# A change to a kernel

A Trainium2 kernel in Tile. Each change is traced through the code before it is run; then its result is given, and at the end why.

## The inputs

From the reference program:

~~~python
D_MODEL = 1024
BATCH = 1
SEQ = 1024
DEPTH = 1
ATT_HEADS = 8
ATT_HEAD_DIM = D_MODEL // ATT_HEADS // 2
ATT_V_DIM = 2 * ATT_HEAD_DIM
ATT_WIDTH = ATT_HEADS * ATT_V_DIM
Q_BLOCK = 128
SSM_WIDTH = D_MODEL // 2
SSM_GROUP = 16
SSM_GROUPS = SSM_WIDTH // SSM_GROUP
SSM_STATE = 64
DT_MIN = 1e-3
DT_MAX = 1e-1
N_BRANCHES = 2
SPLIT_SIZES = [ATT_WIDTH] * 4 + [SSM_WIDTH] * 2 + [D_MODEL] * N_BRANCHES
IN_WIDTH = sum(SPLIT_SIZES)
EPS = 1e-5
kernel_name = 'hybrid_diffattn_s5_gated_block'
_first_inputs = setup_inputs
_narrow_inputs = setup_inputs
~~~

The reference program's inputs, by name, type and shape:

~~~text
x: float32 [1, 1024, 1024]
norm_g: float32 [1, 1024]
w_in: float32 [1, 1024, 7168]
lambda_q1: float32 [1, 64]
lambda_k1: float32 [1, 64]
lambda_q2: float32 [1, 64]
lambda_k2: float32 [1, 64]
subln_g: float32 [1, 128]
w_o_att: float32 [1, 1024, 1024]
ssm_lambda_re: float32 [1, 32, 64]
ssm_lambda_im: float32 [1, 32, 64]
ssm_log_dt: float32 [1, 32]
ssm_b_re: float32 [1, 32, 64, 16]
ssm_b_im: float32 [1, 32, 64, 16]
ssm_c_re: float32 [1, 32, 16, 64]
ssm_c_im: float32 [1, 32, 16, 64]
ssm_d: float32 [1, 32, 16]
w_glu: float32 [1, 512, 512]
b_glu: float32 [1, 512]
w_o_ssm: float32 [1, 512, 1024]
w_out: float32 [1, 1024, 1024]
final_g: float32 [1024]
~~~

## The kernel

This version passes the check below. Parts that the changes do not touch are left out, as marked.

~~~python
import math
from contextlib import ExitStack
import concourse.bass as bass
import concourse.tile as tile
from concourse import mybir
from concourse._compat import with_exitstack
from concourse.masks import make_identity
F32 = mybir.dt.float32
F32R = mybir.dt.float32r
I32 = mybir.dt.int32
AF = mybir.ActivationFunctionType
ALU = mybir.AluOpType
PSUM = bass.MemoryType.PSUM
BIG = 3.0e38
EPS = 1e-5
@with_exitstack
def kernel_body(
    ctx: ExitStack,
    tc: tile.TileContext,
    x: bass.AP,
    norm_g: bass.AP,
    w_in: bass.AP,
# ... lines 23 to 43 left out
):
    nc = tc.nc
    dbg = dbg or {}
    stop = dbg.get("stop", 99)
    D = x.shape[2]
    S = x.shape[1]
    H = 8
    NT = S // 128
# ... lines 52 to 55 left out
    def dump(name, ap):
        if name in dbg:
            nc.sync.dma_start(out=dbg[name], in_=ap)
    const = ctx.enter_context(tc.tile_pool(name="const", bufs=1))
    wst = ctx.enter_context(tc.tile_pool(name="wst", bufs=2))
    psP = ctx.enter_context(tc.tile_pool(name="psP", bufs=2, space=PSUM))
    pctx = ExitStack()
    psS = pctx.enter_context(tc.tile_pool(name="psS", bufs=3, space=PSUM))
    psT = pctx.enter_context(tc.tile_pool(name="psT", bufs=2, space=PSUM))
    psO = pctx.enter_context(tc.tile_pool(name="psO", bufs=1, space=PSUM))
    atp = ctx.enter_context(tc.tile_pool(name="atp", bufs=1, side="right"))
    drm = ctx.enter_context(tc.tile_pool(name="drm", bufs=1, space=bass.MemoryType.DRAM))
    def a4(name, shape=(128, S), dt=F32):
        return atp.tile(list(shape), dt, tag="a4", name=name, bufs=8)
    hctx = ExitStack()
    htp = hctx.enter_context(tc.tile_pool(name="htp", bufs=1, side="right"))
    ident = const.tile([128, 128], F32, name="ident")
    make_identity(nc, ident)
    mhalf = const.tile([128, 4], F32, name="mhalf")
    nc.gpsimd.memset(mhalf, -0.5)
    def rsqrt(dst, m):
        nc.gpsimd.tensor_tensor(out=dst, in0=m, in1=mhalf[:, 0:dst.shape[-1]], op=ALU.pow)
    def exp_exact(base, dst, src, n):
        def tl(k, dt=F32):
            a = base[:, 32 * "xnrpai".index(k):32 * "xnrpai".index(k) + n]
            return a if dt == F32 else a.bitcast(dt)
        v = nc.vector
        xs = tl("x")
# ... lines 84 to 86 left out
        MAG = 12582912.0
# ... lines 88 to 120 left out
    gcol = const.tile([128, 1], F32, name="gcol")
    gp = const.tile([128, 1], F32, name="gp")
    neglam = const.tile([128, 1], F32, name="neglam")
    hTh = htp.tile([128, 8, S], F32R, name="hTh")
    hTl = htp.tile([128, 8, S], F32R, name="hTl")
    raw0 = {}
    warm = const.tile([128, 1], F32, name="warm")
# ... lines 128 to 132 left out
    def raw(k):
        rpools.append(rpools.pop(0))
        return rpools[-1].tile([128, 8, 128], F32, name="wr", bufs=1).rearrange("p k c -> p (k c)").rearrange("p (k c) -> p k c", k=k)
    def wpool():
        wcount[0] += 1
        return wpools[wcount[0] % len(wpools)]
    def load_w0(wap, c0, K=8):
        wr = raw(8)[:, :K]
        nc.sync.dma_start(out=wr, in_=wap[:, c0:c0 + 128].rearrange("(k p) c -> p k c", p=128))
        return wr
    def load_w(wap, c0, K=8, tiles=None, wr=None):
        wp = wpool()
        wh, wl = tiles or (wp.tile([128, 8, 128], F32R, name="wh"), wp.tile([128, 8, 128], F32R, name="wl"))
        wh, wl = wh[:, :K], wl[:, :K]
        if wr is None:
            wr = load_w0(wap, c0, K)
        nc.scalar.activation(out=wh, in_=wr, func=AF.Copy)
        nc.gpsimd.tensor_tensor(out=wl, in0=wr, in1=wh.bitcast(F32), op=ALU.subtract)
        return wh, wl
    v = nc.vector
    gp_ = nc.gpsimd
    class Fill:
        def __init__(self):
            self.units = []
            self.gen = None
        def add(self, load, halves, K=8, rhs=lambda: (hTh, hTl)):
            self.units.append([load, halves, K, rhs, 0, None])
        def load(self, j, s):
            if j < len(self.units):
                u = self.units[j]
                while u[4] <= s:
                    u[5] = u[0](u[4], u[5])
                    u[4] += 1
        def run(self):
            j = 0
            while True:
# ... lines 169 to 174 left out
                for n, (q, b, done) in enumerate(halves):
                    ps = psP.tile([128, 512], F32, tag="P", name="pp")
                    wh, wl = w[q] if isinstance(w, list) else w
                    sl = slice(b * 512, (b + 1) * 512)
                    for k in range(K):
# ... lines 180 to 187 left out
        def __call__(self, n=10 ** 9):
            if self.gen is None:
                self.gen = self.run()
            for _ in range(n):
                if not next(self.gen):
                    return
    F = Fill()
    def unit(c0, done, halves=(0, 1), load=None):
        def ld(s, wr):
            return load_w(w_in2, c0, wr=wr) if s else load_w0(w_in2, c0)
        F.add(load or ld, [(0, b, done) for b in halves])
    def hs_(b):
        return slice(b * 512, (b + 1) * 512)
    ga = []
    def ga_unit(m):
        t = []
        def done(b, ps):
            if b == 0:
                t.append(a4("ga"))
            nc.scalar.activation(out=t[0][:, hs_(b)], in_=ps, func=AF.Tanh, scale=0.5)
            if b == 1:
                ga.append(t[0])
        unit(5120 + m * 128, done)
    uTs = {}
    def u_unit(m, al):
        def done(b, ps):
            if b == 0:
                uTs[m] = al("uT")
            nc.scalar.activation(out=uTs[m][:, hs_(b)], in_=ps, func=AF.Copy)
        unit(4096 + m * 128, done)
    def tt(eng, o, a, b, op):
        eng.tensor_tensor(out=o, in0=a, in1=b, op=op)
    SG = const.tile([128, 1], F32, name="SG")
    v.memset(SG[0:64], 1.0)
    v.memset(SG[64:128], -1.0)
    PR = const.tile([128, 32, 9], F32, name="PR")
    PI = const.tile([128, 32, 9], F32, name="PI")
    r8 = const.tile([128, 32], F32, name="r8")
    cr = const.tile([128, 32], F32, name="cr")
    ci = const.tile([128, 32], F32, name="ci")
    FC = const.tile([128, 32, 16], F32, name="FC")
    FS = const.tile([128, 32, 16], F32, name="FS")
    GC = const.tile([128, 32, 8], F32, name="GC")
    GS = const.tile([128, 32, 8], F32, name="GS")
    def params():
        s1, s2 = a4("scr"), a4("scr")
        at = [256]
        def st(n=32):
            at[0] += n
            return s2[:, at[0] - n:at[0]]
        def blk(k):
            t = s1[:, 256 * k:256 * k + 256] if k < 4 else s2[:, 0:256]
            return t.rearrange("p (a b) -> p a b", b=32)
        A, AL, NN, HS, HC = (blk(k) for k in range(5))
# ... lines 242 to 265 left out
        pt = psT.tile([128, 4, 128], F32, tag="T", name="ptl")
# ... lines 267 to 280 left out
        MAG = 12582912.0
        C1, C2 = 6.28125, 0.0019340515136718750
        C3 = 2.0 * math.pi - C1 - C2
        IT = 1.0 / (2.0 * math.pi)
# ... lines 285 to 294 left out
        for k in range(8):
            f = 1.0 if k == 0 else float(2 ** (k + 2))
            v.tensor_scalar(out=A[:, k, :], in0=thi, scalar1=f, scalar2=None, op0=ALU.mult)
            yield
# ... lines 299 to 314 left out
        SN = NN
# ... lines 316 to 329 left out
        CO = HC
# ... lines 331 to 364 left out
        tt(v, PI[:, :, 1], mag, SN[:, 0, :], ALU.mult)
        yield
        for k in range(2, 9):
            tt(v, t1, PR[:, :, k - 1], PR[:, :, 1], ALU.mult)
            yield
            tt(v, t2, PI[:, :, k - 1], PI[:, :, 1], ALU.mult)
            yield
            tt(v, PR[:, :, k], t1, t2, ALU.subtract)
            yield
            tt(v, t1, PR[:, :, k - 1], PI[:, :, 1], ALU.mult)
            yield
            tt(v, t2, PI[:, :, k - 1], PR[:, :, 1], ALU.mult)
            yield
            tt(v, PI[:, :, k], t1, t2, ALU.add)
            yield
        tt(v, r8, mag, mag, ALU.mult)
        yield
        for _ in range(2):
            tt(v, r8, r8, r8, ALU.mult)
            yield
        v.tensor_scalar(out=nre, in0=PR[:, :, 1], scalar1=-1.0, scalar2=None, op0=ALU.add)
        yield
        tt(v, t1, lre, lre, ALU.mult)
        yield
        tt(v, t2, lim, lim, ALU.mult)
        yield
        tt(v, t1, t1, t2, ALU.add)
        yield
        v.reciprocal(out=rden, in_=t1)
        yield
        tt(v, t1, nre, lre, ALU.mult)
        yield
        tt(v, t2, PI[:, :, 1], lim, ALU.mult)
        yield
        tt(v, t1, t1, t2, ALU.add)
        yield
        tt(v, cr, t1, rden, ALU.mult)
        yield
        tt(v, t1, PI[:, :, 1], lre, ALU.mult)
        yield
        tt(v, t2, nre, lim, ALU.mult)
        yield
        tt(v, t1, t1, t2, ALU.subtract)
        yield
        tt(v, ci, t1, rden, ALU.mult)
        yield
        v.tensor_scalar(out=ci, in0=ci, scalar1=SG, scalar2=-1.0, op0=ALU.mult, op1=ALU.mult)
        yield
    aD = drm.tile([H, 128, S], F32, name="aD")
    with ExitStack() as hs:
        ctx.enter_context(tc.manual_schedule(engines={getattr(mybir.EngineType, n) for n in ['PE', 'DVE']}))
        mctx0 = tc.manual_schedule(engines={mybir.EngineType.Activation, mybir.EngineType.Pool})
        mctx0.__enter__()
        hp = hs.enter_context(tc.tile_pool(name="hp", bufs=1))
        tn = hs.enter_context(tc.tile_pool(name="tn", bufs=3))
        E = hp.tile([128, S], F32, name="E")
        QL0 = hp.tile([128, S], F32R, name="QL0")
        QL1 = a4("QL1", dt=F32R)
        Q0 = hp.tile([128, S], F32R, name="QH0")
        Q1 = hp.tile([128, S], F32R, name="QH1")
        sz = hp.tile([128, S], F32, name="sz")
        vT = hp.tile([128, S], F32, name="vT")
        lo, hi = slice(0, 64), slice(64, 128)
        def d4(name, shape=(128, S), dt=F32):
            return hp.tile(list(shape), dt, tag="d4", name=name, bufs=4)
        hd = [dict() for _ in range(H + 1)]
        def z_unit(h):
            d = hd[h]
            def done(b, ps):
                sl = hs_(b)
                nc.scalar.activation(out=sz[:, sl], in_=ps, func=AF.Tanh, scale=0.5)
                nc.vector.scalar_tensor_tensor(out=sz[:, sl], in0=sz[:, sl], scalar=1.0, in1=ps, op0=ALU.add, op1=ALU.mult)
            unit(3072 + h * 128, done)
        def v_unit(h, **kw):
            d = hd[h]
            def done(b, ps):
                nc.scalar.activation(out=vT[:, hs_(b)], in_=ps, func=AF.Copy)
            unit(2048 + h * 128, done, **kw)
        def v_tr(h, b):
            d = hd[h]
            if b == 0:
                d["vh"] = hp.tile([128, 8, 128], F32R, name="vh")
                d["vl"] = hp.tile([128, 8, 128], F32R, name="vl")
            if True:
                pt = psT.tile([128, 4, 128], F32, tag="T", name="ptv")
                for j in range(4):
                    nc.tensor.transpose(pt[:, j, :], vT[:, (4 * b + j) * 128:(4 * b + j + 1) * 128], ident)
                s4 = slice(4 * b, 4 * b + 4)
                nc.scalar.activation(out=d["vh"][:, s4, :], in_=pt, func=AF.Copy)
                nc.vector.tensor_tensor(out=d["vl"][:, s4, :], in0=pt, in1=d["vh"][:, s4, :].bitcast(F32), op=ALU.subtract)
        def k_unit(h, **kw):
            d = hd[h]
            def done(b, ps):
                if b == 0:
                    d["K0"] = hp.tile([128, S], F32R, name="K0", bufs=2)
                    d["K1"] = hp.tile([128, S], F32R, name="K1", bufs=2)
                sl, K0, K1 = hs_(b), d["K0"], d["K1"]
                nc.scalar.activation(out=K0[lo, sl], in_=ps[lo], func=AF.Copy)
                nc.scalar.activation(out=K1[hi, sl], in_=ps[hi], func=AF.Copy)
                nc.vector.tensor_tensor(out=K0[hi, sl], in0=ps[lo], in1=K0[lo, sl].bitcast(F32), op=ALU.subtract)
                nc.vector.tensor_tensor(out=K1[lo, sl], in0=ps[hi], in1=K1[hi, sl].bitcast(F32), op=ALU.subtract)
            unit(1024 + h * 128, done, **kw)
        def q_unit(h, **kw):
            d = hd[h]
            def done(b, ps):
                sl = hs_(b)
                nc.scalar.activation(out=Q0[lo, sl], in_=ps[lo], func=AF.Copy, scale=-0.125 * 2 ** (h + 1))
                nc.sync.dma_start(out=Q0[hi, sl].bitcast(F32), in_=Q0[lo, sl].bitcast(F32))
                nc.scalar.activation(out=Q1[hi, sl], in_=ps[hi], func=AF.Copy, scale=-0.125 * 2 ** (h + 1))
                nc.sync.dma_start(out=Q1[lo, sl].bitcast(F32), in_=Q1[hi, sl].bitcast(F32))
                nc.vector.scalar_tensor_tensor(out=QL0[lo, sl], in0=ps[lo], scalar=-0.125 * 2 ** (h + 1), in1=Q0[lo, sl].bitcast(F32), op0=ALU.mult, op1=ALU.subtract)
                nc.vector.scalar_tensor_tensor(out=QL1[hi, sl], in0=ps[hi], scalar=-0.125 * 2 ** (h + 1), in1=Q1[hi, sl].bitcast(F32), op0=ALU.mult, op1=ALU.subtract)
            unit(h * 128, done, **kw)
        def stage_a(h, i, c):
            d = hd[h]
            K = (i + 1) * 128
            qs = slice(i * 128, (i + 1) * 128)
            if i % 4 == 0 and c == 0:
                d["zz"] = d.get("zz", []) + [tn.tile([128, 4], F32, name="zz4")]
            QH, QL, KK = ((Q0, QL0, d["K0"]), (Q1, QL1, d["K1"]))[c]
            t = hp.tile([128, S], F32, name=f"t{c}", bufs=2 - c)
            mns = []
            for k0 in range(0, K, 512):
                k1 = min(K, k0 + 512)
                ps = psS.tile([128, 512], F32, tag="S", name="ps")[:, 0:k1 - k0]
                nc.tensor.matmul(ps, QH[:, qs], KK[:, k0:k1], start=True, stop=False)
                nc.tensor.matmul(ps, QL[:, qs], KK[:, k0:k1], start=False, stop=True)
                mn = tn.tile([128, 1], F32, name=f"mn{c}")
                nc.vector.tensor_tensor_reduce(out=t[:, k0:k1], in0=ps, in1=E[:, S - K + k0:S - K + k1], op0=ALU.add, op1=ALU.min,
                                               scale=0.5 ** (h + 1), scalar=mns[0] if mns else BIG, accum_out=mn)
                mns.append(mn)
            mn = mns[-1]
            z = d["zz"][i // 4][:, i % 4:i % 4 + 1] if c == 0 else tn.tile([128, 1], F32, name="z1")
            nc.scalar.activation(out=t[:, :K], in_=t[:, :K], func=AF.Exp, scale=-1.0, bias=mn, accum_out=z)
            if c == 0:
                d["a", i] = t, z
                return
            d["c", i] = zip(d.pop(("a", i)), (t, z))
        def stage_c(h, i):
            d = hd[h]
            K = (i + 1) * 128
            P, Z = d.pop(("c", i))
            rz = tn.tile([128, 1], F32, name="rz")
            nc.vector.reciprocal(out=rz, in_=Z[1])
            cf = tn.tile([128, 1], F32, name="cf")
            nc.vector.scalar_tensor_tensor(out=cf, in0=Z[0], scalar=neglam, in1=rz, op0=ALU.mult, op1=ALU.mult)
            nc.vector.scalar_tensor_tensor(out=P[0][:, :K], in0=P[1][:, :K], scalar=cf, in1=P[0][:, :K], op0=ALU.mult, op1=ALU.add)
            d["pd", i] = P[0]
        def stage_b(h, i):
            d = hd[h]
            pd = d.pop(("pd", i))
            if i % 2 == 0:
                al = d4 if i % 4 == 0 else a4
                d["dT"] = [tuple(al(n, (128, 4, 2, 128), F32R) for n in ("dTh", "dTl")) for b in range(1 + i // 4)]
            for b in range((i + 4) // 4):
                n = min(4, i + 1 - 4 * b)
                pt = psT.tile([128, 4, 128], F32, tag="T", name="ptd")
                for k in range(n):
                    kk = 4 * b + k
                    nc.tensor.transpose(pt[:, k, :], pd[:, kk * 128:(kk + 1) * 128], ident)
                dTh, dTl = (t[:, 0:n, i % 2, :] for t in d["dT"][b])
                nc.scalar.activation(out=dTh, in_=pt[:, :n, :], func=AF.Copy)
                nc.vector.tensor_tensor(out=dTl, in0=pt[:, :n, :], in1=dTh.bitcast(F32), op=ALU.subtract)
        def stage_v(h, i):
            d = hd[h]
            if i % 2 == 1:
                p = i // 2
                if p % 2 == 0:
                    d["po"] = psO.tile([128, 4, 128], F32, tag="O", name="po")
                po = d["po"]
                c0 = 2 * (p % 2)
                for kk in range(i + 1):
                    j0 = 0 if kk < i else 1
                    dTh, dTl = (t[:, kk % 4, j0:2, :] for t in d["dT"][kk // 4])
                    o = po[:, c0 + j0:c0 + 2, :]
                    nc.tensor.matmul(o, d["vh"][:, kk, :], dTh, start=(kk == 0), stop=False)
                    nc.tensor.matmul(o, d["vl"][:, kk, :], dTh, start=False, stop=False)
                    nc.tensor.matmul(o, d["vh"][:, kk, :], dTl, start=False, stop=(kk == i))
        def stage_o(h, g):
            d = hd[h]
            os_ = hp.tile([128, 4, 128], F32, name="os")
            nc.scalar.activation(out=os_, in_=d["po"], func=AF.Copy)
            d["os"] = os_
        def stage_o1(h, g):
            d = hd[h]
            os_ = d["os"]
            pt = psT.tile([128, 4, 128], F32, tag="T", name="pto")
            for j in range(4):
                nc.tensor.transpose(pt[:, j, :], os_[:, j, :], ident)
            on = hp.tile([128, 4, 128], F32, name="on")
            nc.scalar.activation(out=on, in_=pt, func=AF.Copy)
            ss4 = tn.tile([128, 4], F32, name="ss4")
            for j in range(4):
                nc.scalar.activation(out=os_[:, j, :], in_=pt[:, j, :], func=AF.Square, accum_out=ss4[:, j:j + 1])
            d["o1"] = ss4, on
        def stage_o2(h, g):
            d = hd[h]
            ss4, on = d["o1"]
            zz4 = d["zz"][g]
            m4 = tn.tile([128, 4], F32, name="m4")
            v.scalar_tensor_tensor(out=m4, in0=zz4, scalar=EPS, in1=zz4, op0=ALU.mult, op1=ALU.mult)
            v.scalar_tensor_tensor(out=m4, in0=ss4, scalar=1.0 / 128, in1=m4, op0=ALU.mult, op1=ALU.add)
            r4 = tn.tile([128, 4], F32, name="r4")
            rsqrt(r4, m4)
            for j in range(4):
                nc.gpsimd.tensor_scalar(out=on[:, j, :], in0=on[:, j, :], scalar1=r4[:, j:j + 1], scalar2=None, op0=ALU.mult)
            d["on"] = on
        def stage_o3(h, g):
            d = hd[h]
            on = d["on"]
            pt = psT.tile([128, 4, 128], F32, tag="T", name="ptn")
            for j in range(4):
                nc.tensor.transpose(pt[:, j, :], on[:, j, :], ident)
            sl = hs_(g)
            if g == 0:
                d["aT"] = a4("aT")
            nc.vector.scalar_tensor_tensor(out=d["aT"][:, sl], in0=pt.rearrange("p a b -> p (a b)"), scalar=gp, in1=sz[:, sl],
                                           op0=ALU.mult, op1=ALU.mult)
            nc.sync.dma_start(out=aD[h, :, sl], in_=d["aT"][:, sl])
        pre = [d4(n, (128, 8, 128), F32R) for n in ("dTh", "dTl")]
        w0 = {}
        def first(n, fn, c0, tiles=None):
            def load(s, wr):
                if n not in w0:
                    if not s:
                        return raw0[n]
                    w0[n] = load_w(w_in2, c0, tiles=tiles, wr=wr)
                return w0[n]
            return load
        l0 = [(k_unit, first("k", k_unit, 1024)), (q_unit, first("q", q_unit, 0)), (v_unit, first("v", v_unit, 2048, pre))]
        for b in range(2):
            for fn, load in l0:
                fn(0, halves=(b,), load=load)
        z_unit(0)
        for h in range(H):
            if h + 1 < H:
                k_unit(h + 1)
                v_unit(h + 1)
            else:
                ga_unit(0)
                ga_unit(1)
            if h > 0:
                z_unit(h)
            if h + 1 < H:
                q_unit(h + 1)
        u_unit(0, lambda n: vT)
        ga_unit(2)
        ga_unit(3)
        NX = dict(xn=0)
        g1 = a4("g1")[0:1]
        par = params()
        xt_al = [lambda: d4("xt")] * 4 + [lambda: hp.tile([128, S], F32, tag="K0", name="xt", bufs=2), lambda: hp.tile([128, S], F32, tag="K1", name="xt", bufs=2), lambda: hp.tile([128, S], F32, tag="vl", name="xt"), lambda: hp.tile([128, S], F32, tag="vh", name="xt")]
        nc.scalar.dma_start(out=g1, in_=norm_g)
        xts = []
        for s in range(NT):
            xt = xt_al[s]()
            nc.sync.dma_start(out=xt, in_=x2[s * 128:(s + 1) * 128, :])
            xts.append(xt)
            if s in (3, 5, 7):
                n, c0 = {3: ("k", 1024), 5: ("q", 0), 7: ("v", 2048)}[s]
                raw0[n] = a4("wr0", (128, 8, 128))
                nc.sync.dma_start(out=raw0[n], in_=w_in2[:, c0:c0 + 128].rearrange("(k p) c -> p k c", p=128))
        next(par)
        ones = tn.tile([1, 128], F32, name="ones", bufs=1)
        v.memset(ones, 1.0)
        G = hp.tile([128, S], F32, tag="t1", name="G")
        def L(n):
            for _ in range(n):
                if next(par, "lam") == "lam":
                    L.left = 0
                    return
        def X_a(s):
            ss = tn.tile([128, 1], F32, name="xss")
            nc.scalar.activation(out=vT, in_=xts[s], func=AF.Square, scale=1.0 / math.sqrt(D), accum_out=ss)
            if s in ():
                nc.gpsimd.tensor_tensor(out=xn, in0=xts[s], in1=G, op=ALU.mult)
            nc.gpsimd.tensor_scalar(out=ss, in0=ss, scalar1=EPS, scalar2=None, op0=ALU.add)
            rs = tn.tile([128, 1], F32, name="xrs")
            rsqrt(rs, ss)
            if s in ():
                nc.gpsimd.tensor_scalar(out=xn, in0=xn, scalar1=rs, scalar2=None, op0=ALU.mult)
            NX[s] = rs
        def X_b(s):
            rs = NX[s]
            xn = sz if s % 3 == 2 else hp.tile([128, S], F32, tag="t0", name="xn", bufs=2)
            NX[s] = xn,
            if s not in ():
                v.scalar_tensor_tensor(out=xn, in0=xts[s], scalar=rs, in1=G, op0=ALU.mult, op1=ALU.mult)
        def X_c(s, qs=(0, 1)):
            xn = NX[s][0]
            sl = slice(s * 128, (s + 1) * 128)
            for q in qs:
                kq = slice(4 * q, 4 * q + 4)
                pt = psS.tile([128, 4, 128], F32, tag="S", name="ptx")
                for k in range(4):
                    nc.tensor.transpose(pt[:, k, :], xn[:, (4 * q + k) * 128:(4 * q + k + 1) * 128], ident)
                nc.scalar.activation(out=hTh[:, kq, sl], in_=pt, func=AF.Copy)
                v.tensor_tensor(out=hTl[:, kq, sl], in0=pt, in1=hTh[:, kq, sl].bitcast(F32), op=ALU.subtract)
        X_a(0)
        X_a(1)
        X_a(2)
        nc.gpsimd.iota(E, pattern=[[-1, S]], base=S - 128, channel_multiplier=1, allow_small_or_imprecise_dtypes=True)
        nc.gpsimd.affine_select(out=E, in_=E, pattern=[[-1, S]], base=S - 128, channel_multiplier=1, compare_op=ALU.is_ge, fill=BIG)
        for b in range(2):
            pg = psS.tile([128, 512], F32, tag="S", name="pg")
            nc.tensor.matmul(pg, ones, g1[:, b * 512:b * 512 + 512], start=True, stop=True)
            v.tensor_copy(out=G[:, b * 512:b * 512 + 512], in_=pg)
        X_b(0)
        X_b(1)
        X_a(3)
        X_b(2)
        X_c(0)
        F.load(0, 1)
        X_c(1)
        X_b(3)
        X_c(2)
        X_a(4)
        X_c(3)
        F(4)
        X_b(4)
        X_a(5)
        F.load(1, 1)
        X_a(6)
        nc.gpsimd.memset(QL0[64:128].bitcast(F32), 0.0)
        F(8)
        X_b(5)
        L(5)
        X_c(4)
        F(8)
        X_a(7)
        X_b(6)
        L(4)
        X_c(5)
        F.load(2, 1)
        nc.gpsimd.memset(QL1[0:64].bitcast(F32), 0.0)
        F(12)
        X_c(6)
        X_b(7)
        L(7)
        F(12)
        X_c(7)
        F(28)
        L(99)
        mctx0.__exit__(None, None, None)
        CF = lambda t,i,p: (2 if p in (0,1) else 0) if t>=4 else 0
        def P_(t, p):
            i = t % 8
            cost = 0
            n = CF(t, i, p)
            while cost < n:
                cost += next(par, 99) or 1
        for t in range(8 * H + 4):
            h, i = divmod(t, 8)
            if t == 8 * H + 1:
                BSX = a4("BSX", (128, 2, 32, 16))
                for k, (a, b) in enumerate(((ssm_b_re, ssm_b_im), (ssm_b_im, ssm_b_re))):
                    nc.scalar.dma_start(out=BSX[0:64, k], in_=a[0].rearrange("g p h -> p g h"))
                    nc.scalar.dma_start(out=BSX[64:128, k], in_=b[0].rearrange("g p h -> p g h"))
                cre = ssm_c_re[0].rearrange("g h p -> (g h) p")
                cim = ssm_c_im[0].rearrange("g h p -> (g h) p")
                cn = a4("cn", (128, 2, 4, 2, 64))[:, 0]
                nc.scalar.dma_start(out=cn[:, :, 0, :], in_=cre.rearrange("(t r) p -> r t p", r=128))
                nc.scalar.dma_start(out=cn[:, :, 1, :], in_=cim.rearrange("(t r) p -> r t p", r=128))
            h1, i1 = divmod(t - 1, 8)
            if t < 8 * H:
                stage_a(h, i, 0)
            P_(t, 0)
            F(8 if h == 0 else 6)
            if t < 8 * H:
                stage_a(h, i, 1)
            P_(t, 1)
            F(8 if h == 0 else 6)
            if 1 <= t <= 8 * H:
                stage_b(h1, i1)
            if i == 6:
                stage_o2(h, 0)
            if i == 2 and h > 0:
                stage_o2(h - 1, 1)
            P_(t, 2)
            F(8 if h == 0 else 6)
            if t < 8 * H:
                stage_c(h, i)
            if (i == 1 and 0 < h < H) or t == 0:
                v_tr(h, 0)
            P_(t, 3)
            F(9 if h == 0 else 6)
            if (i == 1 and 0 < h < H) or t == 3:
                v_tr(h, 1)
            if 1 <= t <= 8 * H:
                stage_v(h1, i1)
                if i1 in (3, 7):
                    stage_o(h1, i1 // 4)
            if i == 1 and h > 0:
                stage_o1(h - 1, 1)
            if i == 5:
                stage_o1(h, 0)
            if i == 7:
                stage_o3(h, 0)
# ... lines 763 to 768 left out
    mp = mctx.enter_context(tc.tile_pool(name="mp", bufs=1))
    def m4(name, shape=(128, S), dt=F32):
        return mp.tile(list(shape), dt, tag="m4", name=name, bufs=4)
    def u4(name, shape=(128, S), dt=F32):
        return mp.tile(list(shape), dt, tag="u4", name=name, bufs=3)
    sctx = ExitStack()
    sp = sctx.enter_context(tc.tile_pool(name="sp", bufs=1))
    ps5 = sctx.enter_context(tc.tile_pool(name="ps5", bufs=1, space=PSUM))
    btags = {"ptc": "W", "ptW": "W", "pk": "K", "ptU": "U", "px": "X", "py": "Y", "pty": "Y", "ptu0": "W", "ptu1": "U"}
    def bank(name):
        return ps5.tile([128, 4, 128], F32, tag=btags[name], name=name, bufs=2 if btags[name] == "Y" else 1)
    def s4(tag, bufs, shape=(128, S), name=None):
        return sp.tile(list(shape), F32, tag=tag, name=name or tag, bufs=bufs)
    def m2(tag, bufs, shape=(128, 4, 128), name=None):
        return sp.tile(list(shape), F32, tag=tag, name=name or tag, bufs=bufs)
    def bc16(a):
        return a.unsqueeze(2).to_broadcast([128, 32, 16])
    def u_tr(b, q):
        uv = uTs[b].rearrange("p (c j) -> p j c", j=8)
        if q == 0:
            Us[b] = u4("U", (128, 8, 128))
        U = Us[b]
        if True:
            pt = bank("ptu%d" % q).rearrange("p a b -> p (a b)").rearrange("p (g j h) -> p g j h", g=8, j=4)
            for j in range(4):
                nc.tensor.transpose(pt[:, :, j, :], uv[:, 7 - (4 * q + j), :], ident)
            nc.scalar.activation(out=U[:, :, 64 * q:64 * q + 64], in_=pt.rearrange("p g j h -> p g (j h)"), func=AF.Copy)
    Us = {}
    sD = drm.tile([4, 128, S], F32, name="sD")
    def zs_unit(m):
        t = []
        def done(b, ps):
            if b == 0:
                t.append(m4("zs"))
            z = t[0][:, hs_(b)]
            nc.scalar.activation(out=z, in_=ps, func=AF.Tanh, scale=0.5)
            v.scalar_tensor_tensor(out=z, in0=z, scalar=1.0, in1=ps, op0=ALU.add, op1=ALU.mult)
            if b == 1:
                nc.sync.dma_start(out=sD[m], in_=t[0])
        unit(4608 + m * 128, done)
    for fn, m in [('u', 1), ('g', 4), ('z', 0), ('z', 1), ('u', 2), ('z', 2), ('z', 3), ('u', 3), ('g', 5), ('g', 6), ('g', 7)]:
        (zs_unit if fn == "z" else ga_unit if fn == "g" else lambda m: u_unit(m, u4))(m)
    BB = s4("BB", 1, (128, 2, 32, 16))
    bt = m2("XP", 2, (128, 32, 16), "bt")
# ... lines 813 to 816 left out
    CT = s4("CT", 1, (128, 2, 32, 16))
    cws = []
    for i, cb in enumerate((((0, 1.0), (1, -1.0)), ((1, -1.0), (0, -1.0)))):
        cw = m2("xsw", 2, (128, 4, 2, 64), "cw")
        for k, (which, sg) in enumerate(cb):
            v.tensor_scalar(out=cw[:, :, k, :], in0=cn[:, :, which, :], scalar1=sg, scalar2=None, op0=ALU.mult)
        cws.append(cw)
    for k in range(2):
        tt(v, BB[:, k], BSX[:, k], bc16(cr), ALU.mult)
        tt(v, bt, BSX[:, 1 - k], bc16(ci), ALU.mult)
        tt(v, BB[:, k], BB[:, k], bt, ALU.add if k == 0 else ALU.subtract)
    dT = const.tile([128, 32], F32, tag="cr", name="dT")[0:16]
    nc.scalar.dma_start(out=dT, in_=ssm_d[0].rearrange("g h -> h g"))
# ... lines 830 to 837 left out
    NTO = 2
    Toeps = [sp.tile([128, 4, 128], F32, name=f"Toep{i}") for i in range(NTO)]
# ... lines 840 to 844 left out
    def stage_pa(i):
# ... lines 846 to 848 left out
        def pw(a, o, n):
            return a[:, gs, o:o + n].unsqueeze(3).to_broadcast([128, 4, n, 16])
        def cb(a, n):
            return a[:, gs, :].unsqueeze(2).to_broadcast([128, 4, n, 16])
        W = m2("W", 2, (128, 4, 8, 16))
# ... lines 854 to 858 left out
    def stage_pw(i):
        d = sb[i]
        W = d["W"]
        pt = bank("ptW")
        for g in range(4):
            nc.tensor.transpose(pt[:, g, :], W[:, g].rearrange("p j h -> p (j h)"), ident)
        Win = m2("Win", 1)
        nc.scalar.activation(out=Win, in_=pt, func=AF.Copy)
        d.update(Win=Win)
    def stage_pb(i):
        d = sb[i]
        pw, cb, gs, g0 = d["pw"], d["cb"], d["gs"], d["g0"]
        CA = sp.tile([128, 4, 9, 16], F32, name="CA", bufs=2)
        tmp = m2("tc", 1, (128, 4, 8, 16))
        v.tensor_copy(out=CA[:, :, 0, :], in_=CT[:, 0, gs, :])
        tt(v, CA[:, :, 1:9], cb(CT[:, 0], 8), pw(PR, 1, 8), ALU.mult)
        tt(v, tmp, cb(CT[:, 1], 8), pw(PI, 1, 8), ALU.mult)
        tt(v, CA[:, :, 1:9], CA[:, :, 1:9], tmp, ALU.add)
        d.update(CA=CA)
    def stage_pk(i):
        d = sb[i]
        CA, gs, g0 = d["CA"], d["gs"], d["g0"]
        pk = bank("pk")
        for g in range(4):
            nc.tensor.matmul(pk[0:16, g, :], BB[:, 0, g0 + g, :], CA[:, g, 0:8, :].rearrange("p t h -> p (t h)"), start=True, stop=True)
        Kt = m2("W", 2, name="Kt")[0:16]
        nc.scalar.activation(out=Kt, in_=pk[0:16], func=AF.Copy)
        d.update(Kt=Kt)
    def stage_pt(i):
        d = sb[i]
        Kt, gs = d["Kt"], d["gs"]
        Dd = m2("tc", 1, (128, 4, 128), name="Dd")[0:16, :, 0:16]
        tt(v, Dd, dT[:, gs].unsqueeze(2).to_broadcast([16, 4, 16]), ident[0:16, 0:16].unsqueeze(1).to_broadcast([16, 4, 16]), ALU.mult)
        tt(v, Kt[:, :, 0:16], Kt[:, :, 0:16], Dd, ALU.add)
        Toep = Toeps[i % NTO]
        for j in range(8):
            nc.sync.dma_start(out=Toep[16 * (7 - j):16 * (8 - j), :, 16 * j:128], in_=Kt[:, :, 0:128 - 16 * j])
        d.update(Toep=Toep)
    def stage_pc(i):
        d = sb[i]
        gs = d["gs"]
        COS = m2("COS", 2, (128, 4, 8, 16))
        SIN = m2("SIN", 2, (128, 4, 8, 16))
        tcs = m2("tc", 1, (128, 4, 8, 16))
        tsn = m2("tw", 1, (128, 4, 8, 16), "tsn")
        def fine(a):
            return a[:, gs, :].unsqueeze(2).to_broadcast([128, 4, 8, 16])
        def coarse(a):
            return a[:, gs, :].unsqueeze(3).to_broadcast([128, 4, 8, 16])
# ... lines 908 to 913 left out
        COS, SIN = (t.rearrange("p g a b -> p g (a b)") for t in (COS, SIN))
        d.update(COS=COS, SIN=SIN)
    def stage_x1(i):
        d = sb[i]
        U = Us[i // 2]
        pt = bank("ptU")
        for g in range(4):
            nc.tensor.transpose(pt[:, g, :], U[:, 4 * (i % 2) + g, :], ident)
        UT = m2("UT", 2)
        nc.scalar.activation(out=UT, in_=pt, func=AF.Copy)
        d.update(UT=UT)
    def stage_x2(i):
        d = sb[i]
        UT, COS, SIN = d["UT"], d["COS"], d["SIN"]
# ... lines 928 to 935 left out
        XP = m2("XP", 2)
# ... lines 937 to 952 left out
    def stage_x4(i):
        d = sb[i]
        XP, xw_ = d["V"], d["xw"]
        tt(v, XP[:, :, 1:128], XP[:, :, 1:128], xw_[:, :, 0:127], ALU.subtract)
# ... lines 957 to 963 left out
        py = bank("py").rearrange("p a b -> p (a b)").rearrange("p (l g h) -> p l g h", l=8, g=4)
# ... lines 965 to 971 left out
    def stage_yb(i):
        yq, pyf = sb[i]["yq"], sb[i]["pyf"]
        v.scalar_tensor_tensor(out=yq, in0=yq, scalar=1.0, in1=pyf, op0=ALU.add, op1=ALU.mult)
        nc.scalar.activation(out=yq, in_=yq, func=AF.Tanh, scale=math.sqrt(2.0 / math.pi))
    def stage_yc(i):
        yq, pyf = sb[i]["yq"], sb[i]["pyf"]
        v.scalar_tensor_tensor(out=yq, in0=yq, scalar=1.0, in1=pyf, op0=ALU.add, op1=ALU.mult)
    def stage_y2(i):
        b, q = divmod(i, 2)
        if q == 1:
            y1 = y1s[b]
            y = m4("yT")
            for r in range(2):
                pt = bank("pty")
                for l in range(4):
                    nc.tensor.transpose(pt[:, l, :], y1[:, 4 * r + l, :], ident)
                nc.scalar.activation(out=y.rearrange("p (c l) -> p l c", l=8)[:, 4 * r:4 * r + 4, :], in_=pt, func=AF.Copy, scale=0.5)
            yT[b] = y
    tm = [None] * 8
    def gs_unit(m, al):
        def done(b, ps):
            if b == 0:
                tm[m] = al("tm")
            nc.scalar.activation(out=tm[m][:, hs_(b)], in_=ps, func=AF.Tanh, scale=0.5)
        unit(6144 + m * 128, done)
# ... lines 997 to 1005 left out
    NS = 10
# ... lines 1007 to 1019 left out
        F(NS)
        if i > 0:
            stage_y(i - 1)
        stage_x3(i)
        if i % 2 == 1 and i < 7:
            u_tr(i // 2 + 1, 0)
        F(NS)
        if i < 7:
            stage_pw(i + 1)
        if i > 0:
            stage_yb(i - 1)
        if i < 7:
            stage_pc(i + 1)
        F(NS)
        if i < 7:
            stage_pk(i + 1)
        if i > 0:
            stage_yc(i - 1)
        if i % 2 == 1 and i < 7:
            u_tr(i // 2 + 1, 1)
        F(NS)
        if i < 7:
            stage_pt(i + 1)
    gs_unit(0, u4)
    stage_y2(6)
    F(9)
    stage_x4(7)
    F(9)
    stage_y(7)
    F(6)
    stage_yb(7)
    F(6)
    stage_yc(7)
    F(6)
    stage_y2(7)
    sctx.close()
    ps1 = ctx.enter_context(tc.tile_pool(name="ps1", bufs=6, space=PSUM))
    def bank(name):
        return ps1.tile([128, 4, 128], F32, tag="B", name=name)
    xp = mctx.enter_context(tc.tile_pool(name="xp", bufs=1))
    def x4(name, shape=(128, S), dt=F32):
        return xp.tile(list(shape), dt, tag="x4", name=name, bufs=NX)
    NX = 11
    def hl(pairs):
        class R:
            def __getitem__(self, idx):
                return pairs[idx[1]][:, idx[2]]
        return R()
    def split(src, nm, scale, al):
        th = al[0](nm + "h", dt=F32R)
        tl = al[1](nm + "l", dt=F32R)
        nc.scalar.activation(out=th, in_=src, func=AF.Copy, scale=scale)
        if scale == 1.0:
            v.tensor_tensor(out=tl, in0=src, in1=th.bitcast(F32), op=ALU.subtract)
        else:
            v.scalar_tensor_tensor(out=tl, in0=src, scalar=scale, in1=th.bitcast(F32), op0=ALU.mult, op1=ALU.subtract)
        return th, tl
    def w4_unit(wap, c0, halves, rhs):
        def ld(s, wr):
            if not s:
                wr = raw(4)
                nc.sync.dma_start(out=wr, in_=wap[:, c0:c0 + 256].rearrange("(k p) c -> p k c", p=128))
                return wr
            t = [wst.tile([128, 8, 128], F32R, name=n).rearrange("p k c -> p (k c)").rearrange("p (k c) -> p k c", k=4) for n in ("wh", "wl")]
            nc.scalar.activation(out=t[0], in_=wr, func=AF.Copy)
            gp_.tensor_tensor(out=t[1], in0=wr, in1=t[0].bitcast(F32), op=ALU.subtract)
            return [tuple(a[:, :, q * 128:(q + 1) * 128] for a in t) for q in range(2)]
        F.add(ld, halves, K=4, rhs=rhs)
    wst2 = mctx.enter_context(tc.tile_pool(name="wst2", bufs=1))
    rpools.append(wst2)
    bgl = const.tile([128, 4], F32, name="bgl")
    nc.scalar.dma_start(out=bgl, in_=b_glu[0].rearrange("(m p) -> p m", p=128))
    v.tensor_scalar(out=bgl, in0=bgl, scalar1=0.5, scalar2=None, op0=ALU.mult)
    sm = []
    for m in range(4):
        t = (u4 if m < 2 else x4)("sm")
        nc.scalar.dma_start(out=t, in_=sD[m])
        sm.append(t)
    ysp = [split(y, "ys", 1.0, (x4, x4)) for i, y in enumerate(yT)]
    yH, yL = hl([a for a, _ in ysp]), hl([b for _, b in ysp])
    def glu_done(m):
        def done(b, ps):
            sl = hs_(b)
            gt, y = xp.tile([128, 512], F32, name="gt", bufs=2), yT[m][:, sl]
            nc.scalar.activation(out=gt, in_=ps, func=AF.Tanh, scale=0.5, bias=bgl[:, m:m + 1])
            v.scalar_tensor_tensor(out=y, in0=gt, scalar=1.0, in1=y, op0=ALU.add, op1=ALU.mult)
            tt(v, sm[m][:, sl], sm[m][:, sl], y, ALU.mult)
        return done
    TM = [u4, x4, m4, m4, m4, m4, u4, u4]
    gs_unit(1, x4)
    for m in (0, 2):
        w4_unit(w_glu[0], m * 128, [(q, b, glu_done(m + q) if b == 0 else None) for q in range(2) for b in range(2)], lambda: (yH, yL))
        h = F.units[-1][1]
        for q in range(2):
            h[2 * q + 1] = (q, 1, h[2 * q][2])
    for m in range(2, 8):
        gs_unit(m, TM[m])
    F(48 + 96 + 48)
    ssp = [split(a, "ss", 0.25, (x4, x4)) for i, a in enumerate(sm)]
    sH, sL = hl([a for a, _ in ssp]), hl([b for _, b in ssp])
    def ws_done(m, b, ps):
        t = tm[m][:, hs_(b)]
        v.scalar_tensor_tensor(out=t, in0=t, scalar=1.0, in1=ps, op0=ALU.add, op1=ALU.mult)
    for m in range(0, 8, 2):
        w4_unit(w_o_ssm[0], m * 128, [(q, b, lambda b, ps, k=m + q: ws_done(k, b, ps)) for q in range(2) for b in range(2)], lambda: (sH, sL))
    aHs, aLs = [], []
    aH, aL = hl(aHs), hl(aLs)
    msp = []
    MA = [x4] * 5 + [m4] * 2 + [u4]
    def ya_unit(m):
        def ld(s, wr):
            return load_w(w_o_att[0], m * 128, wr=wr) if s else load_w0(w_o_att[0], m * 128)
        mm = []
        def done(b, ps):
            if b == 0:
                mm.extend((MA[m]("mgh", dt=F32R), MA[m]("mgl", dt=F32R)))
            sl = hs_(b)
            g = ga[m][:, sl]
            v.scalar_tensor_tensor(out=g, in0=g, scalar=1.0, in1=ps, op0=ALU.add, op1=ALU.mult)
            tt(v, g, g, tm[m][:, sl], ALU.add)
            nc.scalar.activation(out=mm[0][:, sl], in_=g, func=AF.Copy, scale=0.5)
            v.scalar_tensor_tensor(out=mm[1][:, sl], in0=g, scalar=0.5, in1=mm[0][:, sl].bitcast(F32), op0=ALU.mult, op1=ALU.subtract)
            if b == 1:
                msp.append(tuple(mm))
        F.add(ld, [(0, b, done) for b in range(2)], rhs=lambda: (aH, aL))
    F(6 * 48)
    hctx.close()
    actx = ExitStack()
    ap = actx.enter_context(tc.tile_pool(name="ap", bufs=1, side="right"))
    for m in range(8):
        ya_unit(m)
    for h in range(8):
        t = x4("aT")
        nc.scalar.dma_start(out=t, in_=aD[h])
        aHs.append(ap.tile([128, S], F32R, name="aH", bufs=8))
        aLs.append(ap.tile([128, S], F32R, name="aL", bufs=8))
        for b in range(2):
            sl = hs_(b)
            nc.scalar.activation(out=aHs[h][:, sl], in_=t[:, sl], func=AF.Copy)
            v.tensor_tensor(out=aLs[h][:, sl], in0=t[:, sl], in1=aHs[h][:, sl].bitcast(F32), op=ALU.subtract)
        F(24)
    w_out2 = w_out[0]
    def load_wo(q, n, al):
        th, tl = (f(nm, (128, 2, 512), F32R) for f, nm in zip(al, ("woh", "wol")))
        wr = raw(2)
        nc.sync.dma_start(out=wr, in_=w_out2[256 * q:256 * q + 256, n * 512:(n + 1) * 512].rearrange("(k p) c -> p k c", p=128))
        nc.scalar.activation(out=th, in_=wr, func=AF.Copy)
        gp_.tensor_tensor(out=tl, in0=wr, in1=th.bitcast(F32), op=ALU.subtract)
        return th, tl
    wo0, wo1 = [], []
    for m in range(8):
        F(48)
        if m % 2 == 1:
            wo0.append(load_wo(m // 2, 0, (a4, a4)))
    actx.close()
    fp = ctx.enter_context(tc.tile_pool(name="fp", bufs=1, side="right"))
    Gf = u4("Gf")
    nc.scalar.dma_start(out=Gf, in_=final_g.partition_broadcast(128))
    xr = []
    for s in range(NT):
        t = fp.tile([128, D], F32, name="xr", bufs=NT)
        nc.scalar.dma_start(out=t, in_=x2[s * 128:(s + 1) * 128, :])
        xr.append(t)
    def f4(name, shape, dt):
        return fp.tile(list(shape), dt, tag="f4", name=name, bufs=8)
    for q in range(4):
        wo1.append(load_wo(q, 1, (f4, f4)))
    fss = []
    fsq = x4("fsq")
    for n, wo in enumerate((wo0, wo1)):
        for s in range(NT):
            ps = bank("pf").rearrange("p a b -> p (a b)")
            ssl = slice(s * 128, (s + 1) * 128)
            for k in range(8):
                wh, wl = (t[:, k % 2, :] for t in wo[k // 2])
                nc.tensor.matmul(ps, msp[k][0][:, ssl], wh, start=(k == 0), stop=False)
                nc.tensor.matmul(ps, msp[k][0][:, ssl], wl, start=False, stop=False)
                nc.tensor.matmul(ps, msp[k][1][:, ssl], wh, start=False, stop=(k == 7))
            xs = xr[s][:, n * 512:(n + 1) * 512]
            tt(v, xs, ps, xs, ALU.add)
            gf = Gf[:, n * 512:(n + 1) * 512]
            if n == 0:
                ss = fp.tile([128, 1], F32, name="fss", bufs=NT)
                nc.scalar.activation(out=fsq[:, 0:512], in_=xs, func=AF.Square, scale=1.0 / math.sqrt(D), accum_out=ss)
                gp_.tensor_scalar(out=ss, in0=ss, scalar1=EPS, scalar2=None, op0=ALU.add)
                tt(gp_, xs, xs, gf, ALU.mult)
                fss.append(ss)
            else:
                ms = fp.tile([128, 1], F32, name="fms", bufs=2)
                o1 = fsq[:, (s % 2) * 512:(s % 2) * 512 + 512]
                v.tensor_tensor_reduce(out=o1, in0=xs, in1=xs, op0=ALU.mult, op1=ALU.add, scale=1.0 / D, scalar=fss[s], accum_out=ms)
                rs = fp.tile([128, 1], F32, name="frs", bufs=2)
                rsqrt(rs, ms)
                x0 = xr[s][:, 0:512]
                nc.scalar.activation(out=x0, in_=x0, func=AF.Copy, scale=rs)
                v.scalar_tensor_tensor(out=xs, in0=xs, scalar=rs, in1=gf, op0=ALU.mult, op1=ALU.mult)
                for e, c in ((nc.scalar, slice(0, 512)), (nc.sync, slice(512, D))):
                    e.dma_start(out=out2[ssl, c], in_=xr[s][:, c])
    mctx.close()
_INS = ["x", "norm_g", "w_in", "lambda_q1", "lambda_k1", "lambda_q2", "lambda_k2", "subln_g", "w_o_att",
        "ssm_lambda_re", "ssm_lambda_im", "ssm_log_dt", "ssm_b_re", "ssm_b_im", "ssm_c_re", "ssm_c_im",
        "ssm_d", "w_glu", "b_glu", "w_o_ssm", "w_out", "final_g"]
_OUTS = [((1, 1024, 1024), "float32")]
def kernel(**inputs):
    import numpy as _np
    import concourse.bacc as _bacc
    import concourse.tile as _tile
    from concourse import mybir as _mybir
    from concourse.bass_utils import run_bass_kernel_spmd as _run
    nc = _bacc.Bacc("TRN2", target_bir_lowering=False, num_devices=1)
    arrays, args = {}, []
    for name in _INS:
        a = _np.ascontiguousarray(inputs[name])
        arrays[f"in_{name}_dram"] = a
        args.append(nc.dram_tensor(f"in_{name}_dram", a.shape, _mybir.dt.from_np(a.dtype), kind="ExternalInput").ap())
    for i, (shape, dtype) in enumerate(_OUTS):
        dt = _mybir.dt.from_np(_np.dtype(dtype))
        args.append(nc.dram_tensor(f"out_{i}_dram", shape, dt, kind="ExternalOutput").ap())
    with _tile.TileContext(nc) as tc:
        kernel_body(tc, *args)
    r = _run(nc, [arrays], core_ids=[0])
    return r.results[0]["out_0_dram"]
_INS = ["x", "norm_g", "w_in", "lambda_q1", "lambda_k1", "lambda_q2", "lambda_k2", "subln_g", "w_o_att",
        "ssm_lambda_re", "ssm_lambda_im", "ssm_log_dt", "ssm_b_re", "ssm_b_im", "ssm_c_re", "ssm_c_im",
        "ssm_d", "w_glu", "b_glu", "w_o_ssm", "w_out", "final_g"]
_OUTS = [((1, 1024, 1024), "float32")]
~~~

## The check

Each version is built for the chip and then run in the instruction-level simulator with its race detector on. The run must end, and the outputs must be finite and agree with the reference within bounds. A version can fail by a data race, a semaphore race, a deadlock, NaN or inf, wrong values, a read of memory that it has not written, or a refusal by the build. The simulator fills memory that was never written with NaN and refuses most reads of bytes that still belong to an earlier tile. Tile gives a tile its slot at its first write; tiles of one tag take their slots in the order in which the code first writes them, while other ready work may be reordered; a deadlock over slots is found when the kernel is built.

## Change 1, to the kernel above

~~~diff
--- before.py
+++ after.py
@@ -514,7 +514,7 @@
             d = hd[h]
             pd = d.pop(("pd", i))
             if i % 2 == 0:
-                al = d4 if i % 4 == 0 else a4
+                al = d4 if i % 4 == 0 or (h, i) == (H - 1, 6) else a4
                 d["dT"] = [tuple(al(n, (128, 4, 2, 128), F32R) for n in ("dTh", "dTl")) for b in range(1 + i // 4)]
             for b in range((i + 4) // 4):
                 n = min(4, i + 1 - 4 * b)
@@ -607,7 +607,7 @@
                 z_unit(h)
             if h + 1 < H:
                 q_unit(h + 1)
-        u_unit(0, lambda n: vT)
+        u_unit(0, a4)
         ga_unit(2)
         ga_unit(3)
         NX = dict(xn=0)
@@ -1169,8 +1169,8 @@
     wo0, wo1 = [], []
     for m in range(8):
         F(48)
-        if m % 2 == 1:
-            wo0.append(load_wo(m // 2, 0, (a4, a4)))
+        if m in (1, 3, 5, 6):
+            wo0.append(load_wo(m // 2, 0, (a4, a4) if m < 6 else (x4, a4)))
     actx.close()
     fp = ctx.enter_context(tc.tile_pool(name="fp", bufs=1, side="right"))
     Gf = u4("Gf")
~~~

### Trace

1. The hunks, in order.
 - `stage_b`: for (h, i) = (7, 6) the four dT tiles move from tag `a4` (8 slots, pool `atp`) to tag `d4` (4 slots, pool `hp`).
 - `u_unit(0, a4)`: uT0 leaves `vT` and takes an `a4` slot.
 - The `load_wo` loop: the fourth pair loads at m = 6 instead of 7. `woh` goes to `x4` (11 slots) and `wol` to `a4`.

2. Hunk 1. `al = d4 if i % 4 == 0 or (h, i) == (H - 1, 6) else a4` parses as intended. A tile is (128,4,2,128) F32R, 4 KiB per partition, as for the other `d4` tiles. Do four d4 slots come free? The four tiles of (7,4) are written at t=61 and last read by `stage_v(7,5)` at t=62. The new ones are first written by `stage_b(7,6)` at t=63. `stage_v(7,7)` at t=64 is their last reader, still inside the `hs` block. PE order puts the t=62 matmuls before the t=63 transposes, so no circle forms.

3. Pace of F. A unit is 2 halves × 8 k × 3 matmuls = 48, if one step is one matmul (`run` is partly left out). Before the loop 72 steps run, and head 0 adds 8·33 = 264, giving 336 = 3·48 + 48 + 3·48. Heads 1 to 6 take 192 each. Head 7 runs ga0 (t=56,57), ga1 (58,59), z7 (60,61) and u0 (62,63). Then come ga2 (64,65) and ga3 (66,67).

4. Hunk 2, `a4` occupancy.
 - t=63 before: QL1, ga0, ga1, four dT, aT7 = 8. Now: QL1, ga0, ga1, uT0, aT7 = 5.
 - t=65: ga0, ga1, ga2, uT0, aT7, BSX, cn = 7, without scr.
 - t=66: ga3 makes 8 without scr, which is exactly full.
 aT7 leaves after its second half's DMA; that `stage_o3` call is in the left-out lines and by the pattern falls at t=67. ga4 then fits as the eighth. ga5 comes seven units later, after BSX and cn have been read by the BB and `cw` lines.

5. Could `scr` from `params` still be live at t=66? Its tail is about 60 yields, plus 8 for the A loop and a hidden part. `CF` spends 4 per step from t=4, so 236 by t=62. The exact total is hidden, but the printed parts suggest an end well before t=63.

6. Is uT0 freed before the `a4` slots run out again? `Us[0]` is needed by `stage_x1(0)`, and u_tr(1) runs at i=1, so the hidden u_tr(0) calls precede the loop or sit at its start. The read is `uTs[b].rearrange(...)`, same shape [128, S]; `al("uT")` suits `a4`, and both halves are written by `done`.

7. Hunk 3, indices. `m // 2` for 1, 3, 5, 6 gives 0, 1, 2, 3. `wo0` has four pairs in order. `x4(nm, (128, 2, 512), F32R)` matches its signature. `a4` at m=6: six tiles of wo pairs 0 to 2, ga7, and `wol` in ga6's slot = 8. ya6's `done` reads ga6 within `F(48)` if the pacing is exact. If it lags slightly, only the Pool write waits, and ga6's readers are on DVE and ACT.

8. `x4` slots. The mg tiles of m = 0 to 4 (`MA = [x4] * 5`) hold 10 until the final matmuls. tm1 dies in ya1, and the aT and ss tiles are dead. `woh` takes the eleventh slot. Then `fsq = x4("fsq")` would be a twelfth, so it must wait. Is that a deadlock?

9. fsq's first write is the ACT Square of n=0, s=0. `woh` is last read by the PE at n=0, s=7, k=7. Does PE progress need the Square? `pf` has 6 banks. Bank s=0 is released by `tt(v, xs, ps, xs, ALU.add)` on DVE, which reads only `ps` and `xr`. At n=0 DVE does nothing else, and its first touch of fsq is in n=1. So PE and DVE, in their fixed order, reach s=7, `woh` is freed, and fsq gets the slot. No later ACT work feeds the PE, since the `wo1` splits come earlier in the code. The cost is only delayed Squares.

10. The moved raw load. `raw(2)` at m=6 rotates among bufs=1 pools while ya7 is in flight. A pending `wr` holds back the sync DMA and its own readers; the ACT and Pool readers of the `wr` that holds the slot can still proceed. `woh` is written by ACT, and Pool reads it in `wol`'s subtraction, all in SBUF with legal dtypes. `actx.close()` still follows ya7.

11. Weighing. No value changes: every tile keeps its data, scale and shape. The riskiest new access is fsq's first write with eleven x4 tiles live. It closes through `tt(v, xs, ps, xs, ALU.add)`, which releases the banks without ACT. Next is the full `a4` tag at t=66, where the count is exactly 8 without scr. The forecast is that the build finds slots for all tiles and the outputs agree; the residual risk is a slot deadlock from hidden lines.

Verdict before the run: it passes the check (chance of passing: 82 in 100).

### Result

The version passed the check.

## Why change 1 passed

A near version deadlocked:

~~~text
DeadlockException: Deadlock detected!
Tile aT_6104 (needed by I-6105, InstTensorScalarPtr from kernel.py::581) is waiting for a slot of tag 'a4' of pool 'atp' (bufs=8); all of that tag's slots are held by dTh_6060, dTh_6062, dTl_6061, dTl_6063, ga_5479, ga_5660, scr_153, uT_5997.
Tile wr_6335 (needed by I-6336, InstDMACopy from kernel.py::141) is waiting for a slot of tag 'wr' (without tag= or offset=, a tile's tag is its name) of pool 'wst' (bufs=1); all of that tag's slots are held by wr_6329.
Tile ptd_6133 (needed by I-6134, InstMatmult from kernel.py::524) is waiting for a slot of tag 'T' of pool 'psT' (bufs=2); all of that tag's slots are held by ptd_6126, ptn_6099.
[cut]
~~~

From that version to this one:

~~~diff
--- before.py
+++ after.py
@@ -515,5 +515,5 @@
             pd = d.pop(("pd", i))
             if i % 2 == 0:
-                al = d4 if i % 4 == 0 else a4
+                al = d4 if i % 4 == 0 or (h, i) == (H - 1, 6) else a4
                 d["dT"] = [tuple(al(n, (128, 4, 2, 128), F32R) for n in ("dTh", "dTl")) for b in range(1 + i // 4)]
             for b in range((i + 4) // 4):
@@ -1170,6 +1170,6 @@
     for m in range(8):
         F(48)
-        if m % 2 == 1:
-            wo0.append(load_wo(m // 2, 0, (a4, a4)))
+        if m in (1, 3, 5, 6):
+            wo0.append(load_wo(m // 2, 0, (a4, a4) if m < 6 else (x4, a4)))
     actx.close()
     fp = ctx.enter_context(tc.tile_pool(name="fp", bufs=1, side="right"))
~~~

The near version fails at tag `a4` (8 slots) when `stage_o3(7, 0)` first writes aT at t=63. The near version's message lists the holders: two dTh, two dTl, two ga, one scr and one uT, eight in all, with aT waiting. That version already gives uT an `a4` slot but still takes the (7,6) dT tiles from `a4`.

The four dT slots are freed only after `stage_v(7, 7)` at t=64. That needs `stage_b(7, 7)`, whose DVE subtraction stands behind the aT write in DVE's fixed order. The message also shows the later ptd waiting for a psT slot that ptn, read by the aT write, still holds. So the circle closes.

`al = d4 if i % 4 == 0 or (h, i) == (H - 1, 6) else a4` removes the four dT tiles from that count. The d4 slots are free in time: the (7,4) tiles are last read by `stage_v(7, 5)` at t=62. At the aT write `a4` then holds ga, ga, scr, uT and aT, 5 of 8. QL1 had its last read in `stage_a(7, 7, 1)` just before.

In the original kernel `u_unit(0, lambda n: vT)` kept uT out of `a4`, so aT was the eighth. The rule, from the setup and the message, is that a first write waits for a free slot of its tag. The wr wait is likely a knock-on.

On a chip. No chip run of this version is shown, and a pass in the simulator leaves that open.

The trace in hindsight. The forecast was right. Step 2 with step 4 decided it: the dT tiles leave `a4` and fit in `d4`.

Step 5 is false: "the printed parts suggest an end well before t=63". It was a guess over left-out lines, and the message shows scr_153 still held when aT asks at t=63.

Step 4 therefore undercounts. "QL1, ga0, ga1, uT0, aT7 = 5" leaves out scr: those names with scr make 6, though QL1 is done before aT is written. The "before" list in the same step has the same fault: its total of 8 is right at the aT write, but the eighth holder is scr and not QL1. Its t=66 figure, "exactly full", allows no scr; the pass settles only that no slot deadlock arose there.

The `stage_o3` second-half timing and the `u_tr(0)` place in step 6 rested on left-out lines. Steps 7 to 9 hold on recount, step 7 given its pacing; the pass settles the fsq doubt.

To carry over. When a tile is moved into a shared slot tag, list every holder at each later first write of that tag, including scratch tiles of a generator still being stepped, and check whether freeing them depends on work queued behind the waiting write.
